# A change to a kernel

A Trainium2 kernel in raw Bass. Each change is traced through the code before it is run; then its result is given, and at the end why.

## The inputs

From the reference program:

~~~python
D_MODEL = 1024
BATCH = 1
SEQ = 512
DEPTH = 2
GRID_W = 64
CTX_LEN = 256
ROPE_BASE = 10000.0
ALPHA = (2 * DEPTH) ** 0.25
BETA = (8 * DEPTH) ** -0.25
N_EVEN = (DEPTH + 1) // 2
N_ODD = DEPTH // 2
Q_BLOCK = 128
EPS = 1e-5
NEG = -1e30
H_MLA = 8
MLA_NOPE = 64
MLA_ROPE = 32
MLA_V = 64
MLA_Q_LORA = 384
MLA_KV_LORA = 256
H_RET = 4
RET_DK = 128
RET_DV = 128
RET_CHUNK = 128
AB_IN = MLA_Q_LORA + MLA_KV_LORA + MLA_ROPE + 2 * H_RET * RET_DK + 2 * H_RET * RET_DV
AB_MIX = H_MLA * MLA_V + H_RET * RET_DV
H_M = 8
M_DK = 64
M_DV = 128
M_CHUNK = 64
CONV_W = 3
M_IN = 2 * H_M * M_DK + 2 * H_M * M_DV + 4 * H_M
M_MIX = H_M * M_DV
D_FF = -(-8 * D_MODEL // (3 * 256)) * 256
kernel_name = 'hybrid_mla_retention_mlstm_dit'
_drawn_inputs = setup_inputs
def setup_inputs(seed: int = 0) -> dict:
    key = jax.random.key(seed)
    ks = jax.random.split(key, 24)
    f32 = jnp.float32
    D = D_MODEL
    def nrm(k, shape, s):
        return s * jax.random.normal(k, shape, f32)
    ret_base = jnp.log1p(-(2.0 ** (-5.0 - jnp.arange(H_RET, dtype=f32))))
    f_lin = jnp.linspace(3.0, 6.0, H_M, dtype=f32)
    zeros_h = jnp.zeros((H_M,), f32)
    gate_base = jnp.stack([zeros_h, f_lin, zeros_h, f_lin])
    return {
        'x': nrm(ks[0], (BATCH, SEQ, D), 1.0),
        'c': nrm(ks[1], (BATCH, D), 1.0),
        'ctx': nrm(ks[2], (BATCH, CTX_LEN, D), 1.0),
        'c_ctx': nrm(ks[3], (D,), 1.0),
        'mod_w': nrm(ks[4], (DEPTH, D, 6 * D), 0.5 * D ** -0.5),
        'mod_b': nrm(ks[5], (DEPTH, 6 * D), 0.02),
        'ln_g': 1.0 + nrm(ks[6], (DEPTH, 2, D), 0.02),
        'ln_b': nrm(ks[7], (DEPTH, 2, D), 0.02),
        'ffn_w_in': nrm(ks[8], (DEPTH, D, 2 * D_FF), D ** -0.5),
        'ffn_w_out': nrm(ks[9], (DEPTH, D_FF, D), BETA * D_FF ** -0.5),
        'ab_w_in': nrm(ks[10], (N_EVEN, D, AB_IN), D ** -0.5),
        'mla_q_norm': 1.0 + nrm(ks[11], (N_EVEN, MLA_Q_LORA), 0.02),
        'mla_w_uq': nrm(ks[12], (N_EVEN, MLA_Q_LORA, H_MLA * (MLA_NOPE + MLA_ROPE)), MLA_Q_LORA ** -0.5),
        'mla_kv_norm': 1.0 + nrm(ks[13], (N_EVEN, MLA_KV_LORA), 0.02),
        'mla_w_ukv': nrm(ks[14], (N_EVEN, MLA_KV_LORA, H_MLA * (MLA_NOPE + MLA_V)), MLA_KV_LORA ** -0.5),
        'ret_log_decay': ret_base * (1.0 + nrm(ks[15], (N_EVEN, 2, H_RET), 0.05)),
        'ab_w_out': nrm(ks[16], (N_EVEN, AB_MIX, D), BETA * AB_MIX ** -0.5),
        'm_w_in': nrm(ks[17], (N_ODD, D, M_IN), D ** -0.5),
        'm_conv_w': nrm(ks[18], (N_ODD, CONV_W, 2 * H_M * M_DK), CONV_W ** -0.5),
        'm_conv_b': nrm(ks[19], (N_ODD, 2 * H_M * M_DK), 0.02),
        'm_gate_b': gate_base[None] + nrm(ks[20], (N_ODD, 4, H_M), 0.1),
        'm_norm_g': 1.0 + nrm(ks[21], (N_ODD, M_MIX), 0.02),
        'm_w_out': nrm(ks[22], (N_ODD, M_MIX, D), BETA * M_MIX ** -0.5),
    }
def setup_inputs(seed=0):
    import zlib
    import numpy as np
    out = dict(_drawn_inputs(seed))
    spreads = {}
    factors = {'ctx': 3.534,
     'c_ctx': 2.898,
     'mod_b': 4.931,
     'mla_q_norm': 8.0,
     'mla_w_uq': 8.0,
     'mla_kv_norm': 8.0,
     'mla_w_ukv': 3.29,
     'ret_log_decay': 3.245,
     'm_conv_b': 8.0,
     'm_norm_g': 8.0}
    for name, (base, spread) in spreads.items():
        noise = np.random.default_rng([zlib.crc32(name.encode()), seed]).standard_normal(out[name].shape)
        drawn = base * np.exp(spread * noise) if base else spread * noise
        out[name] = __import__('jax').numpy.asarray(drawn.astype(out[name].dtype))
    for name, factor in factors.items():
        out[name] = (out[name] * factor).astype(out[name].dtype)
    return out
~~~

## The kernel

This version passes the check below. Parts that the changes do not touch are left out, as marked.

~~~python
from contextlib import ExitStack
import numpy as np
import concourse.bass as bass
from concourse import mybir
F32 = mybir.dt.float32
F32R = mybir.dt.float32r
ALU = mybir.AluOpType
ACT = mybir.ActivationFunctionType
AX = mybir.AxisListType
P = 128
D = 1024
KD = D // P
LAT, CTX = 512, 256
T = LAT + CTX
TT = T // P
LT = LAT // P
# ... lines 17 to 22 left out
DQ = NOPE + ROPE
# ... lines 24 to 27 left out
D_FF = -(-8 * D // (3 * 256)) * 256
# ... lines 29 to 31 left out
UNIT = 1024
# ... lines 33 to 42 left out
V_QN, V_KVN, V_CW, V_CB, V_NG = 80, 83, 85, 109, 117
# ... lines 44 to 47 left out
K_ID, K_ONE, K_RR, K_RM = 0, 128, 256, 384
# ... lines 49 to 87 left out
def build(nc, x, c, ctx, c_ctx, mod_w, mod_b, ln_g, ln_b, ffn_w_in, ffn_w_out, ab_w_in, mla_q_norm, mla_w_uq,
# ... lines 89 to 91 left out
    def sb(name, shape, dt=F32, at=None):
        return (at or es).enter_context(nc.sbuf_tensor(name, shape, dt))
    def under(*specs):
        st = ExitStack()
        r = [sb(name, shape, dt, at=st) for name, shape, dt in specs]
        st.close()
        return r if len(r) > 1 else r[0]
# ... lines 99 to 101 left out
    ident, ones = kc[:, K_ID:K_ID + P], kc[:, K_ONE:K_ONE + P]
    rot_ret, rot_mla = kc[:, K_RR:K_RR + P], kc[:, K_RM:K_RM + P]
    selx = under(("selx", [P, KD, T], F32R))
    xT = sb("xT", [P, KD, T])
    ring = sb("ring", [P, RING, UNIT])
    vcol = sb("vcol", [P, P])
# ... lines 108 to 110 left out
    mrow = sb("mrow", [2, D])
# ... lines 112 to 115 left out
    _, u0 = under(("u0_pad", [P, 4 * T], F32), ("u0", [P, 2, T], F32R))
    _, nx, whi1 = under(("nx_pad", [P, 2 * LAT], F32), ("nx", [P, 2, LAT], F32R), ("whi1", [P, 2, UNIT], F32R))
# ... lines 118 to 122 left out
    ph = phase()
    xin = sb("xin", [P, TT, D], at=ph)
# ... lines 125 to 128 left out
    hx = under(("hx", [P, 2, KD, T], F32R))
    hx_raw = under(("hx_raw", [P, 2, KD, T], F32))
# ... lines 131 to 133 left out
    kh, mtmp = under(("kh", [P, H_MLA, T], F32), ("mtmp", [P, LAT], F32))
# ... lines 135 to 140 left out
    wsp_in0 = under(("wsp_in0", [P, 2, 2, UNIT], F32R))
# ... lines 142 to 144 left out
    ph = phase()
# ... lines 146 to 161 left out
    ph = phase()
    _, wsp_out0 = under(("wsp_out0_pad", [P, 320], F32), ("wsp_out0", [P, 2, 2, UNIT], F32R))
    qh = sb("qh", [P, H_MLA, T], at=ph)
    att = sb("att", [P, TT, H_MLA * MLA_V], at=ph)
    pa, qrope = lnbuf[:, 0:2, :], lnbuf[:, 4:6, :]
    Q_ROPE, Q_NOPE, KV_NOPE, KV_V = 0, H_MLA * ROPE, 0, H_MLA * NOPE
    QG = P // ROPE
    paT = sb("paT", [P, 2, T], at=ph)
    NI = H_MLA * TT
    nmx = sb("nmx", [P, NI], at=ph)
    den = sb("den", [P, 2, NI], at=ph)
# ... lines 173 to 179 stand in the diff
    mk = sb("mk", [P, H_M // 2, T], at=m1)
    wgr, wgf, wg, selr = under(("wgr", [P, KD, 4 * H_M], F32), ("wgf", [P, KD, P], F32), ("wg", [P, 2, KD, P], F32R),
                               ("selr", [P, SEL_W], F32))
    mv = sb("mv", [P, TT, H_M, M_DV + 1], at=m1)
    hlo1 = under(("hlo1", [P, KD, T], F32R))
    hlo1_raw = under(("hlo1_raw", [P, KD, T], F32))
    mo = sb("mo", [P, LT, H_M * M_DV], at=m1)
    qs = sb("qs", [P, 2, 2, LAT], at=m1)
    acol = sb("acol", [P, 2, LT, H_M], at=m1)
    wcol = sb("wcol", [P, 2, TT, H_M], at=m1)
    fcol = sb("fcol", [P, 2, LT, H_M], at=m1)
    negm = lnbuf[:, :, :].rearrange("p a t -> p (a t)")[:, 0:2 * LAT].rearrange("p (d t) -> p d t", d=2)
    ph = phase()
    wlo1 = sb("wlo1", [P, 2, UNIT], F32R, at=ph)
    gb = sb("gb", [P, 1], at=ph)
    qr = under(("qr", [P, 2, LAT], F32))
    cpad = sb("cpad", [P, 2, T + 4], at=ph)
    cacc = sb("cacc", [P, 2, T + 2], at=ph)
    li = sb("li", [P, 2, T], at=ph)
    lf = sb("lf", [P, 2, T], at=ph)
    gt = sb("gt", [P, 2, T], at=ph)
    gbc = sb("gbc", [P, 2, T], at=ph)
    wr = lf
    qx = sb("qx", [P, 2, LAT], F32R, at=ph)
    ph.close()
    ph = phase()
    _, wsp_out1 = under(("wsp_out1_pad", [P, 816], F32), ("wsp_out1", [P, 2, 2, UNIT], F32R))
    pe_ = sb("pe", [P, 2, 2, 2, LAT], at=ph)
    kw = sb("kw", [P, 2, 2, TT, P], at=ph)
    stt_ = sb("states", [P, 2, 2, LT, M_DV + 1], at=ph)
    hbt = sb("hbt", [P, 2, 2, 2, M_DV], at=ph)
    dab = sb("dab", [P, 2, 2, 2], at=ph)
    dcol = sb("dcol", [P, 2, 2, LT], at=ph)
# ... lines 213 to 218 stand in the diff
    hhi = sb("hhi", [P, KD, T], F32R, at=ph)
    hlo_raw = under(("hlo_raw", [P, KD, T], F32))
    hlo = sb("hlo", [P, KD, T], F32R, at=ph)
    ZW = T + 4
    uhi, ulo = under(("uhi", [P, 8, T], F32R), ("ulo", [P, 8, T], F32R))
    zhi, zlo = sb("zhi", [P, KD, ZW], F32R, at=ph), sb("zlo", [P, KD, ZW], F32R, at=ph)
    wsplit = sb("wsplit", [P, RING, 2, UNIT], F32R, at=ph)
    sg = sb("sg", [P, 2, T], at=ph)
    hu = sb("hu", [P, 2, T], at=ph)
    late_c = sb("late_c", [P, 2, 2, 4], at=ph)
    ph.close()
# ... lines 230 to 233 left out
    ph = phase()
    orow = sb("orow", [P, LT, D], at=ph)
    ph.close()
    PS = [es.enter_context(nc.psum_tensor(f"ps{i}", [P, 1024], F32)) for i in range(4)]
    def half(i):
        return PS[i // 2][:, 512 * (i % 2):512 * (i % 2) + 512]
    N_IN0, N_OUT, N_FFN, N_IN1 = 22, KD, sum(2 * nj + KD for _, nj in THIRDS), 24
# ... lines 241 to 248 left out
    for stage, count in STAGES:
        NB[stage], UB[stage], SB[stage] = len(freed_by), u, v
        for _ in range(count):
# ... lines 252 to 259 left out
    for stage, _ in STAGES:
# ... lines 261 to 266 left out
    NT = (T, LAT)
    SEGS = (((0, LAT, 0), (LAT, T, 1)), ((0, LAT, 0),))
    ALL_SEGS = SEGS[0]
# ... lines 270 to 292 left out
    oT_mm, oT_hi, oT_ev, z_ev = sem("oT_mm"), sem("oT_hi"), sem("oT_ev"), sem("z_ev")
# ... lines 294 to 300 left out
    m_o, m_num, mvar, mrstd, mn_done = (sem(s) for s in ("m_o", "m_num", "mvar", "mrstd", "mn_done"))
# ... lines 302 to 310 left out
    NP = H_M // 2
# ... lines 312 to 318 left out
        return PS[2 + i % 2]
    M_SCALE, R_SCALE, A_SCALE = M_DK ** -0.5, RET_D ** -0.5, DQ ** -0.5
    N_ATT = H_MLA * TT
    MLA = [("q_rope", g) for g in range(H_MLA // QG)] + [(kind, i) for kind in ("q_nope", "k_nope") for i in range(H_MLA // 2)] \
        + [("values", i) for i in range(TT // 2)]
    M_MOD = 5
    def mla_pair(m):
        return PS[(0, 2, 1)[m % 3]]
    def op_pair(i):
        return PS[i % 4]
    def ln_pairs(i):
        return (PS[0], PS[1]) if i % 2 else (PS[2], PS[3])
# ... lines 331 to 336 stand in the diff
    @block.sync
    def _(sp):
        def unit(n, dst, src):
            sp.dma_start(dst, src).then_inc(landed[n % RING], 16)
        def slot_free(n):
            if n >= RING:
                direct, i = freed_by[n - RING]
                sp.wait_ge(unit_done if direct else lo_made, i + 1)
        def mod_units(l, g):
            for k in range(KD):
                n = NB[f"mod{l}{g}"] + k
                slot_free(n)
                unit(n, ring[:, n % RING, :], mod_w[l, k * P:(k + 1) * P, g * D:(g + 1) * D])
# ... lines 350 to 441 left out
    def _(pe):
# ... lines 443 to 446 left out
        pe.transpose(half(0)[:, 0:96], brow[0:96, :], ident[0:96, 0:96])
        pe.transpose(half(1)[:, 0:V_ROWS], vrow[0:V_ROWS, :], ident[0:V_ROWS, 0:V_ROWS]).then_inc(vec_T, 1)
# ... lines 449 to 465 left out
        def mod_columns(l, g, pair):
            pe.wait_ge(mod_row, MOD_AT[l, g])
            for b in range(KD):
                mm = pe.transpose(pair[:, 2 * b:2 * b + 2], mrow[0:2, b * P:(b + 1) * P], ident[0:2, 0:2])
# ... lines 470 to 473 left out
        for k in range(KD):
# ... lines 475 to 477 left out
            for t in range(TT):
                mm = pe.transpose(PS[b][:, t * P:(t + 1) * P], xin[:, t, k * P:(k + 1) * P], ident)
# ... lines 480 to 496 left out
        def project(dst, w_hi, w_lo, h_hi, h_lo, first, last, segs):
            for w, h, st, sp_ in ((w_hi, h_hi, first, False), (w_hi, h_lo, False, False), (w_lo, h_hi, False, last)):
                for a, b, _ in segs:
                    mm = pe.matmul(dst[:, a:b], w, h[:, a:b], start=st, stop=sp_)
            return mm
        def rotate(r, bank, mat, src, lo, hi, done, evac):
            if r >= 2:
                pe.wait_ge(evac, r - 1)
            pe.matmul(bank[lo:hi, :], mat[lo:hi, lo:hi], src, start=True, stop=True).then_inc(done, 1)
        def rms_sums(first, count):
            for c in range(first, first + count):
                for a, b, _ in ALL_SEGS:
# ... lines 509 to 514 left out
        def feature_chunk(f, ks):
            hi = DQ if f == 5 else P
            split_unit("in0", f)
            for k in ks:
                if f < 2:
                    pe.wait_ge(input_lo, k + 1)
                w_hi, w_lo = (wsp_in0[:, a, f % 2, k * P:k * P + hi] for a in range(2))
                mm = project(PS[f % 3][0:hi, :], w_hi, w_lo, hx[:, 0, k, :], hx[:, 1, k, :], k == 0, k == KD - 1, ALL_SEGS)
# ... lines 523 to 551 left out
        def token_major(stage, i0, banks, wsp, h_hi, h_lo, ready):
            for q in range(4):
                i = i0 + q
                split_unit(stage, i)
                for k in (2 * q, 2 * q + 1):
                    w_hi, w_lo = (wsp[a][:, i % 2, 512 * (k % 2):512 * (k % 2) + 512] for a in range(2))
                    for t, b in banks:
# ... lines 559 to 561 left out
                        mm = three(half(b), ((h_hi[:, k, cols], w_hi), (h_lo[:, k, cols], w_lo)), k == 0, k == KD - 1)
                mm.then_inc(unit_done, 1)
        in0_parts = ((wsp_in0[:, 0], wsp_in0[:, 1]), hx[:, 0], hx[:, 1])
# ... lines 565 to 573 left out
        def ret_scores(h):
            pe.wait_ge(rope_done, 6 + h)
            for i, (j, seg) in enumerate(RET_TILES):
# ... lines 577 to 581 left out
                a, b, _ = ALL_SEGS[seg]
# ... lines 583 to 615 left out
        for m, (kind, i) in enumerate(MLA):
# ... lines 617 to 631 left out
            else:
                nk, k0 = (KKV, KQ) if kind == "k_nope" else (KQ, 0)
                for k in range(nk):
                    w, c0 = {"q_rope": (wuq, Q_ROPE), "q_nope": (wuq, Q_NOPE), "k_nope": (wukv, KV_NOPE)}[kind]
                    w = w[:, k, c0 + i * P:c0 + (i + 1) * P]
                    for a, b, _ in ALL_SEGS:
# ... lines 638 to 651 left out
        def att_scores(it):
# ... lines 653 to 660 left out
            for a, b, _ in (ALL_SEGS if t < LT else ALL_SEGS[1:]):
                mm = pe.matmul(PS[it % 2][:, a:b], qh[0:DQ, h, t * P:(t + 1) * P], kh[0:DQ, h, a:b], start=True, stop=True)
            mm.then_inc(att_s, 1)
        def att_transpose(it):
# ... lines 665 to 669 left out
            for j in range(0 if t < LT else LT, TT):
                mm = pe.transpose(PS[2][:, j * P:(j + 1) * P], pa[:, it % 2, j * P:(j + 1) * P], ident)
# ... lines 672 to 685 left out
        for i in range(N_ATT + 2):
            if i < N_ATT:
                att_scores(i)
            if i >= 2:
                att_values(i - 2)
            if 1 <= i <= N_ATT:
                att_transpose(i - 1)
            q, k = divmod(i - ATT_MOD_FIRST, ATT_MOD_STEP)
            if 0 <= q < len(ATT_MODS):
                if k == 0:
                    pe.wait_ge(mod_ev, MOD_AT[ATT_MODS[q - 1] if q else (0, 2)])
                if k < KD:
# ... lines 698 to 719 stand in the diff
                for k in range(KD):
# ... lines 721 to 727 stand in the diff
            mod_rows(*first, PS[2], 0, 3)
            ln_sums(i)
            mod_rows(*first, PS[2], 3, KD)
            if second:
                pe.wait_ge(z_ev, z)
                mod_rows(*second, PS[3], 0, 3)
            mod_columns(*first, PS[2])
            if second:
                mod_rows(*second, PS[3], 3, KD)
                mod_columns(*second, PS[3])
            pe.wait_ge(mod_ev, MOD_AT[second or first])
        def ln_sums(i):
            l = i // 2
            for q, (src, ready, count) in enumerate(((s1, ln_sum1, i + 1), (s2, ln_sum2, KD * (i + 1)))):
                pe.wait_ge(ready, count)
                for a, b, _ in SEGS[l]:
                    mm = pe.matmul(ln_pairs(i)[q][:, a:b], ones, src[:, a:b], start=True, stop=True)
                mm.then_inc(ln_mm, 1)
        def ffn(l):
            U, J = FB[l], JB[l]
            z0 = ZB[l] + KD
            for third, (j0, nj) in enumerate(THIRDS):
                def tile(s, k, hi, lo, last):
                    return project(PS[s], w_part(s, 0)[:, k * P:(k + 1) * P], w_part(s, 1)[:, k * P:(k + 1) * P], hi, lo, k == 0, last, SEGS[l])
# ... lines 752 to 800 left out
                with pe.Fori(0, 2) as it:
                    for s in range(4):
                        if s < 2:
                            pe.wait_ge(h_done, J + nj - 1 + s + H_CREDIT)
                        pe.wait_ge(z_ev, it * 4 + (z0 + KD * third + s - 3))
                        pe.wait_ge(lo_made, it * 4 + (U + s + 1))
                        for k in range(nj):
                            if s == 0:
                                pe.wait_ge(ulo_done, J + k + 1)
                            mm = tile(s, k, *hidden(third, k), k == nj - 1)
                        mm.then_inc(ffn_tile, 1)
                U += KD
# ... lines 813 to 819 stand in the diff
            w_hi, w_lo = (w[:, f % 2, k * P:(k + 1) * P] for w in (whi1, wlo1))
            return project(PS[f % 3], w_hi, w_lo, hT1[:, k, :], hlo1[:, k, :], k == 0, k == KD - 1,
                           ALL_SEGS if f >= 4 else ALL_SEGS[:1])
        pe.wait_ge(gate_w, 6)
        for k in range(KD + 2 * LAG):
            if k < KD:
                pe.wait_ge(input_lo, 2 * KD + k + 1)
                mm = project(PS[3], wg[:, 0, k, :], wg[:, 1, k, :], hT1[:, k, :], hlo1[:, k, :], k == 0, k == KD - 1, ALL_SEGS)
                if k == KD - 1:
                    mm.then_inc(gate_mm, 1)
            for f, kf in ((0, k - LAG), (1, k - 2 * LAG)):
                if 0 <= kf < KD:
# ... lines 832 to 843 left out
        in1_parts = ((whi1, wlo1), hT1, hlo1)
# ... lines 845 to 847 left out
        for d in range(2):
            for t in range(LT):
                at = (d * LT + t) * H_M
                pe.transpose(half(7)[:, at:at + H_M], li[0:H_M, d, t * P:(t + 1) * P], ident[0:H_M, 0:H_M])
        pe.wait_ge(floor_ok, 1)
        for d in range(2):
            for t in range(LT):
                at = (2 * LT + d * LT + t) * H_M
                pe.transpose(half(7)[:, at:at + H_M], gbc[0:H_M, d, t * P:(t + 1) * P], ident[0:H_M, 0:H_M])
        pe.wait_ge(wr_exp, 1)
        for d in range(2):
            for t in range(TT):
                at = (4 * LT + d * TT + t) * H_M
                mm = pe.transpose(half(7)[:, at:at + H_M], wr[0:H_M, d, t * P:(t + 1) * P], ident[0:H_M, 0:H_M])
# ... lines 862 to 865 left out
        for k in range(KD):
            split_unit("in1", 16 + k)
            for b in (4, 5, 6, 7, 0, 1, 2, 3):
# ... lines 869 to 871 left out
                mm = three(half(b), ((hT1[:, k, cols], whi1[:, k % 2, c0:c0 + 512]), (hlo1[:, k, cols], wlo1[:, k % 2, c0:c0 + 512])),
                           k == 0, k == KD - 1)
            mm.then_inc(unit_done, 1)
        def key_rows(p):
# ... lines 876 to 880 left out
            for t in range(TT):
                mm = pe.transpose(PS[1][:, t * P:(t + 1) * P], mk[:, p, t * P:(t + 1) * P], ident)
# ... lines 883 to 951 left out
        for p in range(1, NP + 1):
            i = LT * (p - 1)
            if p < NP:
                key_rows(p)
                max_rows(p, 0)
            m_values(i)
            if p < NP:
                query_rows(p)
                max_rows(p, 1)
            m_values(i + 1)
            if p < NP:
                m_scores(p)
            m_values(i + 2)
# ... lines 965 to 971 stand in the diff
        for k in range(KD):
            pe.wait_ge(x_new, k + 1)
            for t in range(LT):
                mm = pe.transpose(PS[t][:, k * P:(k + 1) * P], xT[:, k, t * P:(t + 1) * P], ident)
                if k == KD - 1:
                    mm.then_inc(out_mm, 1)
    @block.scalar
    def _(act):
        steps = 0
        def step(ins):
            nonlocal steps
# ... lines 983 to 985 left out
        rows = [(c[0], V_C, 8), (c_ctx, V_CC, 8), (ln_g.rearrange("l s n -> (l s n)"), V_LG, 32),
                (ln_b.rearrange("l s n -> (l s n)"), V_LB, 32), (mla_q_norm[0], V_QN, KQ), (mla_kv_norm[0], V_KVN, KKV),
                (m_conv_w[0].rearrange("w n -> (w n)"), V_CW, 24), (m_conv_b[0], V_CB, 8), (m_norm_g[0], V_NG, 8)]
        act.dma_start(kc[:, :], consts[:, 0:K_BASE]).then_inc(consts_in, 16)
        for src, at, nr in rows:
# ... lines 991 to 997 left out
        act.activation(scol[:, :], vcol[:, V_C:V_C + 16], ACT.Silu).then_inc(scol_ok, 1)
        def split_high(stage, i, w_hi, width=UNIT):
# ... lines 1000 to 1003 left out
            act.activation(w_hi[:, i % 2, :], ring[:, n % RING, :], ACT.Copy).then_inc(hi_made, 1)
        def next_input(i, hi, raw, scale, bias, ready, first, split=None):
            segs = ALL_SEGS if i < 3 else SEGS[1]
            split_after = {0: (0, 1), 2: (6, 7)}.get(i)
            for k in range(KD):
                act.wait_ge(ready, first + k + 1)
                for a, b, v in segs:
                    ins = act.activation(raw[:, k, a:b], xT[:, k, a:b], ACT.Identity, bias=bias(k, v), scale=scale(k, v))
                ins.then_inc(input_full, 1)
                act.wait_ge(input_full, KD * i + k + 1)
                act.activation(hi[:, k, 0:b], raw[:, k, 0:b], ACT.Copy).then_inc(input_hi, 1)
# ... lines 1015 to 1019 left out
        next_input(0, hx[:, 0], hx_raw[:, 1], lambda k, v: modc[:, 0, 1, k, v:v + 1], lambda k, v: modc[:, 0, 0, k, v:v + 1],
                   xT_ev, 0,
                   lambda i: split_high("in0", i, wsp_in0[:, 0]))
        def strips(h):
            b, lgf, lgb = h % 2, h, H_RET + h
            act.wait_ge(strip_in, 2 * h + 1)
            act.activation(strip[:, b, 0:REL_W], strip[:, b, 0:REL_W], ACT.Exp, scale=lgc[:, 0, lgf:lgf + 1])
            act.activation(strip[:, b, REL_W:], rel[:, 0:S2_W], ACT.Exp, scale=lgc[:, 0, lgf:lgf + 1], bias=lgc[:, 2, lgf:lgf + 1])
            act.activation(stripb, stripb, ACT.Exp, scale=lgc[:, 1, lgb:lgb + 1]).then_inc(strip_exp, 1)
            act.wait_ge(strip_in, 2 * h + 2)
            act.activation(stripb[:, 0:S2_W], rel[:, 0:S2_W], ACT.Exp, scale=lgc[:, 1, lgb:lgb + 1],
                           bias=lgc[:, 3, lgb:lgb + 1]).then_inc(strip_exp, 1)
        def inverse_rms(i, k):
            act.wait_ge(rms_mm, i + 1)
            act.activation(rms[:, i, :], PS[3][:, 0:T], ACT.Ln, scale=1.0 / (k * P), bias=epsc[:, :]).then_inc(rms_ln, 1)
            act.wait_ge(rms_ln, i + 1)
            act.activation(rms[:, i, :], rms[:, i, :], ACT.Exp, scale=-0.5).then_inc(rms_ready, 1)
        act.wait_ge(eps_ok, 1)
        for f in range(NF):
# ... lines 1039 to 1049 left out
            act.activation(dst, src, ACT.Copy).then_inc(ip_ev, 1)
# ... lines 1051 to 1059 left out
        for i in range(3):
            act.activation(rv[:, 2 * i:2 * i + 2, :], PS[i][:, :].rearrange("p (t d) -> p t d", t=2), ACT.Copy).then_inc(ip_ev, 1)
# ... lines 1062 to 1066 left out
        def ret_copy(h):
            act.wait_ge(ret_o, h + 1)
            for seg, (a, b) in enumerate(((0, LT), (LT, TT))):
                ins = act.activation(rv[:, a:b, h * RET_D:(h + 1) * RET_D],
                                     half(4 + 2 * (h % 2) + seg)[:, 0:(b - a) * P].rearrange("p (t d) -> p t d", d=P), ACT.Copy)
# ... lines 1072 to 1078 left out
        for m, (kind, i) in enumerate(MLA):
            if m == 3:
                act.wait_ge(ret_var, 1)
                step(act.activation(rrs[:, :], rmv[:, :, 1], ACT.Ln, bias=epsc[:, :]))
                act.activation(rrs[:, :], rrs[:, :], ACT.Exp, scale=-0.5).then_inc(ret_rstd, 1)
            act.wait_ge(mp_mm, m + 1)
            pair = mla_pair(m)
            if kind == "q_rope":
                ins = act.activation(qrope[:, i, :], pair[:, 0:T], ACT.Copy, scale=A_SCALE)
            elif kind == "values":
                ins = act.activation(va[:, 2 * i:2 * i + 2, :], pair[:, :].rearrange("p (t d) -> p t d", t=2), ACT.Copy)
            else:
                dst, scale = (qh, A_SCALE) if kind == "q_nope" else (kh, 1.0)
                for j in range(2):
                    ins = act.activation(dst[0:NOPE, 2 * i + j, :], pair[NOPE * j:NOPE * (j + 1), 0:T], ACT.Copy, scale=scale)
# ... lines 1094 to 1101 left out
        def att_copy(it):
# ... lines 1103 to 1105 left out
            act.activation(paT[:, it % 2, 0:LAT], PS[2][:, 0:LAT], ACT.Copy).then_inc(att_tA, 1)
# ... lines 1107 to 1111 left out
        def ln_square(i, m):
# ... lines 1113 to 1117 left out
            act.activation(sq[:, m % 2, 0:NT[l]], xT[:, m, 0:NT[l]], ACT.Square).then_inc(ln_sq, 1)
        def layer_norm(i):
            l, nt = i // 2, NT[i // 2]
# ... lines 1121 to 1123 left out
            act.activation(lnm[:, 0:nt], sums, ACT.Copy, scale=1.0 / D)
            act.activation(s1[:, 0:nt], sums, ACT.Square, scale=1.0 / D).then_inc(ln_mean, 1)
            act.wait_ge(ln_var, i + 1)
            step(act.activation(lnr[:, 0:nt], s2[:, 0:nt], ACT.Ln))
            act.activation(lnr[:, 0:nt], lnr[:, 0:nt], ACT.Exp, scale=-0.5).then_inc(ln_rstd, 1)
        def from_norm(i, hi, raw, split):
            act.wait_ge(gains_ok, i + 1)
            next_input(i + 1, hi, raw, lambda k, v: gain[:, i, 0, k, v:v + 1], lambda k, v: gain[:, i, 1, k, v:v + 1],
                       ln_norm, KD * i, split)
        def late_high(l, m):
            act.wait_ge(z_ev, ZB[l] + m + 1)
            for a, b, v in SEGS[l]:
                ins = act.activation(zhi[:, m, a:b], xT[:, m, a:b], ACT.Copy, scale=gain[:, 2 * l, 0, m, v:v + 1])
            ins.then_inc(z_hi, 1)
        def ffn_split(l, u, s, width, n_of):
            act.wait_ge(landed[(NB[f"ffn{l}"] + s) % RING], n_of)
            if not isinstance(u, int) or u - 3 + TILE_CREDIT > 0:
                act.wait_ge(ffn_tile, u + (TILE_CREDIT - 3))
# ... lines 1142 to 1157 stand in the diff
                    split_high(f"out{l}", m + 2, w_hi)
                else:
                    ffn_split_static(l, m + 2 - KD, UNIT)
                if m == 0:
                    act.wait_ge(gains_ok, 2 * l + 1)
                late_high(l, m)
                ln_square(2 * l, m)
            act.wait_ge(unit_done, UB[f"out{l}"] + KD)
            ffn_split_static(l, 2, UNIT)
            ffn_split_static(l, 3, UNIT)
            layer_norm(2 * l)
        def ffn(l):
            nt, first = NT[l], NB[f"ffn{l}"]
# ... lines 1171 to 1174 left out
            def late_silu(j):
                act.wait_ge(late_gate, 2 * l + j + 1)
                for a, b, v in SEGS[l]:
                    ins = act.activation(sg[:, j, a:b], sg[:, j, a:b], ACT.Silu, bias=late_c[:, j, 1, 2 * v + 1:2 * v + 2])
                ins.then_inc(silu_done, 1)
            def late_u(j):
                act.wait_ge(h_done, JB[l] + j + 1 + H_CREDIT)
                act.activation(hidden(0, j)[0][:, 0:nt], hu[:, j, 0:nt], ACT.Copy).then_inc(uhi_done, 1)
# ... lines 1183 to 1193 left out
            for third, (j0, nj) in enumerate(THIRDS):
# ... lines 1195 to 1198 left out
                def high(it, jj):
# ... lines 1200 to 1202 left out
                    act.activation(dst, hu[:, jj, 0:nt], ACT.Copy).then_inc(uhi_done, 1)
# ... lines 1204 to 1213 left out
                        v = V + 4 * last + 2 * jj + q + 2
                        split_static(v, UNIT if jj == 0 else nj * P)
                    silu(last, jj)
                    high(last, jj)
                V += 2 * nj
                for m in range(KD):
                    if m + 2 < KD:
                        split_static(V + m + 2, nj * P)
                    elif third < 2:
                        split_static(V + m + 2, UNIT)
                    if third == 2:
                        ln_square(2 * l + 1, m)
# ... lines 1226 to 1232 stand in the diff
        for g in range(4):
            act.dma_start(gb[32 * g:32 * g + H_M, :], m_gate_b[0, g].unsqueeze(1)).then_inc(gate_in, 16)
        act.dma_start(selr[0:NROW, :], consts[0:NROW, K_SEL:K_SEL + SEL_W]).then_inc(gate_in, 16)
        from_norm(1, hT1, hlo1_raw, lambda i: split_high("in1", i, whi1))
        act.wait_ge(gate_in, 16 * 6)
        split_high("in1", 2, whi1)
        act.wait_ge(gate_mm, 1)
        for g, dst in enumerate((li, gt, li, gt)):
            act.activation(dst[0:H_M, g // 2, :], PS[3][32 * g:32 * g + H_M, 0:T], ACT.Identity,
                           bias=gb[32 * g:32 * g + H_M, :]).then_inc(gate_ev, 1)
        def conv_in(f):
            if f >= 2:
# ... lines 1245 to 1250 left out
            ins = act.activation(cpad[:, f % 2, 1:1 + LAT], PS[f % 3][:, 0:LAT], ACT.Copy)
            if f >= 4:
                ins = act.activation(cpad[:, f % 2, LAT + 3:T + 3], PS[f % 3][:, LAT:T], ACT.Copy)
            ins.then_inc(f_ev, 1)
        def conv_out(f):
            act.wait_ge(conv_done, f + 1)
            bias = vcol[:, V_CB + f:V_CB + f + 1]
# ... lines 1258 to 1274 left out
        act.activation(gbc[0:H_M, :, 0:LAT], gbc[0:H_M, :, 0:LAT], ACT.Exp, scale=-1.0).then_inc(floor_ok, 1)
# ... lines 1276 to 1282 left out
        act.activation(qx[0:H_M, :, :], qr[0:H_M, :, :], ACT.Copy).then_inc(qx_hi, 1)
        act.wait_ge(rows_ok, 1)
        act.activation(nx[0:H_M, :, :], negm[0:H_M, :, :], ACT.Copy).then_inc(nx_hi, 1)
        act.activation(selx[0:NROW, 0:SEL_W // (T - LAT), LAT:T], selr[0:NROW, :].rearrange("p (k n) -> p k n", n=T - LAT),
                       ACT.Copy).then_inc(sel_ok, 1)
        pairs = ((0, 1, 2), (3, 0, 1))
        for g in range(2):
            for i in range(10 + 4 * g, 14 + 4 * g):
                split_high("in1", i, whi1)
            for i, b in enumerate(pairs[g]):
                for q in range(2):
                    ins = act.activation(mv[:, 2 * i + q, 4 * g:4 * g + 4, 0:M_DV],
                                         half(2 * b + q).rearrange("p (h d) -> p h d", h=4), ACT.Copy)
# ... lines 1296 to 1299 left out
        for t in (2, 3, 0, 1):
            act.activation(mo[:, t, :], PS[t][:, :], ACT.Sigmoid).then_inc(vg_ev, 1)
        act.wait_ge(tr_ev, 3)
        def m_inverse_std(i):
# ... lines 1304 to 1306 left out
            act.activation(mrs[:, cols], mrs[:, cols], ACT.Exp, scale=-0.5).then_inc(mrstd, 1)
# ... lines 1308 to 1313 left out
                for c in range(LT):
                    cols = slice(c * P, (c + 1) * P)
                    ins = act.activation(pe_[:, p % 2, b, d, cols], half(d)[:, cols], ACT.Exp, bias=acol[:, d, c, h:h + 1])
                ins.then_inc(mexp, 1)
        m_exps(0, 0)
        m_exps(0, 1)
        for p in range(1, NP + 1):
            i = LT * (p - 1)
            if p < NP:
                m_exps(p, 0)
            if p >= 2:
                m_inverse_std(p - 2)
# ... lines 1326 to 1332 stand in the diff
            g, b = V_LG + KD * 3 + k, V_LB + KD * 3 + k
            act.activation(xT[:, k, 0:LAT], xT[:, k, 0:LAT], ACT.Identity, bias=vcol[:, b:b + 1],
                           scale=vcol[:, g:g + 1]).then_inc(x_new, 1)
        for t in (0, 2):
            act.wait_ge(out_mm, t + 1)
            act.activation(orow[:, t, :], PS[t][:, :], ACT.Copy).then_inc(out_ev[t % 2], 1)
    @block.vector
    def _(dve):
        steps = 0
        def step(ins):
            nonlocal steps
            steps += 1
# ... lines 1345 to 1351 left out
        dve.tensor_copy(vcol[:, 0:V_ROWS], half(1)[:, 0:V_ROWS]).then_inc(vec_ev, 1)
# ... lines 1353 to 1381 left out
        def low_chunk(i, k, hi, lo, raw):
            n = T if i < 3 else LAT
            dve.wait_ge(input_hi, KD * i + k + 1)
            dve.tensor_tensor(lo[:, k, 0:n], raw[:, k, 0:n], hi[:, k, 0:n].bitcast(F32), ALU.subtract).then_inc(input_lo, 1)
        for k in range(KD):
            low_chunk(0, k, hx[:, 0], hx[:, 1], hx_raw[:, 1])
        def gains(i):
            l, g0 = ((0, 3), (1, 0), (1, 3))[i]
            for v in range(2):
                sc, sh = modc[:, l, g0 + 1, :, v], modc[:, l, g0, :, v]
                dve.tensor_tensor(gain[:, i, 0, :, v], sc, vcol[:, V_LG + KD * i:V_LG + KD * (i + 1)], ALU.mult)
                step(dve.tensor_tensor(gain[:, i, 1, :, v], sc, vcol[:, V_LB + KD * i:V_LB + KD * (i + 1)], ALU.mult))
                ins = dve.tensor_tensor(gain[:, i, 1, :, v], gain[:, i, 1, :, v], sh, ALU.add)
            ins.then_inc(gains_ok, 1)
        dve.tensor_scalar(again[:, :], vcol[:, V_LG:V_LG + 64], ALPHA, None, ALU.mult)
# ... lines 1397 to 1400 left out
        for c in range(KQ + KKV):
            i = 0 if c < KQ else 1
            dve.wait_ge(rms_ready, i + 1)
            dve.scalar_tensor_tensor(cqkv[:, c, :], cqkv[:, c, :], vcol[:, V_QN + c:V_QN + c + 1], rms[:, i, :],
                                     ALU.mult, ALU.mult).then_inc(cq_norm, 1)
        def rope(r, bank, X, tab, tmp, lo, hi, mm, ev, done):
            dve.wait_ge(mm, r + 1)
            dve.tensor_tensor(tmp[lo:hi, :], bank[lo:hi, :], tab[lo:hi, 1, :], ALU.mult).then_inc(ev, 1)
            step(dve.tensor_tensor(X, X, tab[lo:hi, 0, :], ALU.mult))
            dve.tensor_tensor(X, X, tmp[lo:hi, :], ALU.add).then_inc(done, 1)
# ... lines 1411 to 1439 left out
        def ret_weigh(h):
            if h >= 2:
                dve.wait_ge(ret_o, h - 1)
            for i, (j, seg) in enumerate(RET_TILES):
                s = 8 * h + i
                dve.wait_ge(ret_s, s + 1)
                a, b, _ = ALL_SEGS[seg]
# ... lines 1447 to 1524 left out
        def z_update(l, g, m, pair):
            for a, b, v in SEGS[l]:
# ... lines 1527 to 1529 left out
        def ln_sum(i, m, z):
            nt = NT[i // 2]
# ... lines 1532 to 1540 left out
        def layer_norm(i, parts=None, mod=None, mod2=None, between=None):
            nt = NT[i // 2]
            dve.wait_ge(ln_mm, 2 * i + 2)
            dve.wait_ge(ln_mean, i + 1)
            step(dve.scalar_tensor_tensor(s2[:, 0:nt], ln_pairs(i)[1][:, 0:nt], 1.0 / D, s1[:, 0:nt], ALU.mult, ALU.subtract))
# ... lines 1546 to 1574 left out
        def late_low(l, m):
            dve.wait_ge(z_hi, KD * l + m + 1)
            for a, b, v in SEGS[l]:
# ... lines 1578 to 1580 left out
        def late_tile(l, j, g, dst):
            nt, nc_ = NT[l], 2 * (2 - l)
# ... lines 1583 to 1589 left out
            dve.wait_ge(ffn_tile, FT[l] + 2 * j + 2 + TILE_CREDIT)
            late_tile(l, j, 1, sg[:, j, :]).then_inc(late_gate, 1)
        def late_values(l, j):
            dve.wait_ge(uhi_done, JB[l] + j - 1 + U_CREDIT)
            step(late_tile(l, j, 0, hu[:, j, :]))
        def late_product(l, j):
            dve.wait_ge(silu_done, JB[l] + j + 1)
            for a, b, v in SEGS[l]:
                ins = dve.scalar_tensor_tensor(hu[:, j, a:b], hu[:, j, a:b], late_c[:, j, 0, 2 * v + 1:2 * v + 2], sg[:, j, a:b],
                                               ALU.add, ALU.mult)
            ins.then_inc(h_done, 1)
        def late_rest(l, j):
# ... lines 1602 to 1616 stand in the diff
                g_at, b_at = NT[l] + 2 * v, NT[l] + 2 * v + 1
                g_, b_ = gain[:, 2 * l, 0, :, v], gain[:, 2 * l, 1, :, v]
                step(dve.tensor_scalar(zhi[:, :, g_at], g_, -1.0, None, ALU.mult))
                step(dve.tensor_copy(zhi[:, :, b_at], b_))
                dve.scalar_tensor_tensor(zlo[:, :, g_at], g_, -1.0, zhi[:, :, g_at].bitcast(F32), ALU.mult, ALU.subtract)
                ins = dve.tensor_tensor(zlo[:, :, b_at], b_, zhi[:, :, b_at].bitcast(F32), ALU.subtract)
            ins.then_inc(z_cols, 1)
            for m in range(KD):
                dve.wait_ge(unit_done, UB[f"out{l}"] + m + 1)
                dve.wait_ge(xa_done, KD * 2 * l + m + 1)
                z_update(l, 2, m, op_pair(m))
                if m >= 1:
                    late_low(l, m - 1)
                    ln_sum(2 * l, m - 1, ZB[l] + m)
            late_low(l, KD - 1)
            ln_sum(2 * l, KD - 1, ZB[l] + KD)
            parts = {3: late_gates, 4: late_values, 5: late_product, 7: late_rest}
            layer_norm(2 * l, (hhi, hlo, hlo_raw), between=lambda k: parts[k](l, 0) if k in parts else None)
            for part in (late_gates, late_values, late_product, late_rest):
                part(l, 1)
        def ffn(l):
            nt = NT[l]
            V, J, z0 = 0, JB[l], ZB[l] + KD
            for third, (j0, nj) in enumerate(THIRDS):
                with dve.Fori(0 if third else 1, nj // 2) as it:
                    for jj in range(2):
# ... lines 1643 to 1647 left out
                        hi = uhi[:, bass.ds(j, 1), 0:nt].rearrange("p a t -> p (a t)")
                        lo = ulo[:, bass.ds(j, 1), 0:nt].rearrange("p a t -> p (a t)")
                        dve.tensor_tensor(lo, hu[:, jj, 0:nt], hi.bitcast(F32), ALU.subtract).then_inc(ulo_done, 1)
# ... lines 1651 to 1653 left out
                    if third == 0:
                        dve.wait_ge(xa_done, KD * (2 * l + 1) + m + 1)
                    else:
                        dve.wait_ge(z_ev, z0 + KD * (third - 1) + m + 1)
                    z_update(l, 5, m, PS[m % 4])
                    if third == 2 and m >= 1:
                        ln_sum(2 * l + 1, m - 1, z0 + 2 * KD + m)
                V += KD
                J += nj
            ln_sum(2 * l + 1, KD - 1, z0 + 3 * KD)
            if l == 0:
# ... lines 1665 to 1671 stand in the diff
        dve.scalar_tensor_tensor(g_, z_, -1.0, z_, ALU.mult, ALU.min).then_inc(ls_in, 1)
        def conv(f):
            w = LAT if f < 4 else T + 2
            dve.wait_ge(f_ev, f + 1)
            if f >= 2:
                dve.wait_ge(silu_ev, f - 1)
            y = cacc[:, f % 2, 0:w]
            def tap(i):
                return vcol[:, V_CW + 8 * i + f:V_CW + 8 * i + f + 1]
            step(dve.tensor_scalar(y, cpad[:, f % 2, 1:1 + w], tap(1), None, ALU.mult))
            step(dve.scalar_tensor_tensor(y, cpad[:, f % 2, 0:w], tap(0), y, ALU.mult, ALU.add))
# ... lines 1683 to 1770 left out
        def m_denominators(i):
# ... lines 1772 to 1783 left out
            for b in range(2):
                at = 512 * b + M_DV + 1
                cols_ = slice((2 * p + b) * M_DV, (2 * p + b + 1) * M_DV)
                ins = dve.scalar_tensor_tensor(hb[:, c, cols_], out_bank(i)[:, at:at + M_DV], dd[:, b, 1:2], hbt[:, i % 2, b, 0, :],
                                               ALU.mult, ALU.add)
            ins.then_inc(m_num, 1)
        def m_stats(i):
            p, c = divmod(i, LT)
            dve.wait_ge(m_num, i + 1)
            for h in (2 * p, 2 * p + 1):
                ins = dve.bn_stats(mst[:, h * LT + c, :], hb[:, c, h * M_DV:(h + 1) * M_DV])
# ... lines 1795 to 1803 left out
        for p in range(1, NP + 1):
            i = LT * (p - 1)
            if p < NP:
# ... lines 1807 to 1811 left out
            if p < NP:
# ... lines 1813 to 1815 left out
            if p < NP:
# ... lines 1817 to 1819 left out
            if p < NP:
                m_states(p)
            m_denominators(i + 3)
            m_stats(i + 2)
        step(m_stats(LT * NP - 1))
        m_aggregate(NP - 1)
        dve.wait_ge(mrstd, NP)
        for h in (H_M - 2, H_M - 1):
            for t in range(LT):
                j = h * LT + t
                dst = hb[:, t, h * M_DV:(h + 1) * M_DV]
                ins = dve.tensor_scalar(dst, dst, mmv[:, j, 0:1], mrs[:, j:j + 1], ALU.subtract, ALU.mult)
        step(ins)
        cols = slice((H_M - 2) * M_DV, H_M * M_DV)
# ... lines 1834 to 1840 stand in the diff
            dve.tensor_copy(orow[:, t, :], PS[t][:, :]).then_inc(out_ev[t % 2], 1)
    @block.gpsimd
    def _(pool):
        def scale_chunk(k):
            pool.wait_ge(input_full, k + 1)
            pool.tensor_scalar(xT[:, k, 0:T], xT[:, k, 0:T], ALPHA, None, ALU.mult).then_inc(xa_done, 1)
        def residual_chunk(i, k):
            nt = NT[(i + 1) // 2]
            pool.wait_ge(input_full, KD * (i + 1) + k + 1)
            pool.tensor_scalar(xT[:, k, 0:nt], xT[:, k, 0:nt], again[:, KD * i + k:KD * i + k + 1],
                               again[:, 32 + KD * i + k:32 + KD * i + k + 1], ALU.mult, ALU.add).then_inc(xa_done, 1)
        def layer_norm(i):
            nt = NT[i // 2]
# ... lines 1854 to 1856 left out
        def split_low(stage, i, w_hi, w_lo):
            n = NB[stage] + i
            pool.wait_ge(hi_made, SB[stage] + i + 1)
            pool.tensor_tensor(w_lo[:, i % 2, :], ring[:, n % RING, :], w_hi[:, i % 2, :].bitcast(F32),
# ... lines 1861 to 1865 left out
        def out_projection(l, wsp):
            split_low(f"out{l}", 0, wsp[:, 0], wsp[:, 1])
            split_low(f"out{l}", 1, wsp[:, 0], wsp[:, 1])
            for m in range(KD):
                if m + 2 < KD:
                    split_low(f"out{l}", m + 2, wsp[:, 0], wsp[:, 1])
                else:
                    ffn_low(l, FB[l] + m + 2 - KD + 1, m + 2 - KD, UNIT)
                ln_sum(2 * l, m)
            for v in (2, 3):
                ffn_low(l, FB[l] + v + 1, v, UNIT)
            layer_norm(2 * l)
        def ln_sum(i, m):
            nt = NT[i // 2]
# ... lines 1880 to 1885 left out
        def ffn(l):
            def low(u, s, width):
                ffn_low(l, u, s, width)
            full = sum(2 * nj + KD for _, nj in THIRDS[:2]) + 2 * THIRDS[2][1]
# ... lines 1890 to 1915 left out
        out_projection(0, wsp_out0)
# ... lines 1917 to 1951 left out
        def m_normalise(p):
            pool.wait_ge(mrstd, p + 1)
            for h in (2 * p, 2 * p + 1):
                for t in range(LT):
                    j = h * LT + t
                    dst = hb[:, t, h * M_DV:(h + 1) * M_DV]
# ... lines 1958 to 1961 left out
            pool.tensor_tensor(mo[:, :, cols], mo[:, :, cols], hb[:, :, cols], ALU.mult).then_inc(mn_done, 1)
        m_select(0, 0)
        m_select(0, 1)
        for p in range(1, NP + 1):
            i = LT * (p - 1)
            if p < NP:
                m_select(p, 0)
            if p < NP:
# ... lines 1970 to 1972 left out
        out_projection(1, wsp_out1)
# ... lines 1974 to 1978 left out
def kernel(**inputs):
# ... lines 1980 to 1990 left out
    args.append(nc.dram_tensor("out", (1, LAT, D), F32, kind="ExternalOutput").ap())
# ... lines 1992 to 1994 left out
~~~

## The check

Each version is built for the chip and then run in the instruction-level simulator with its race detector on. The run must end, and the outputs must be finite and agree with the reference within bounds. A version can fail by a data race, a semaphore race, a deadlock, NaN or inf, wrong values, a read of memory that it has not written, or a refusal by the build. The simulator fills memory that was never written with NaN and refuses most reads of bytes that still belong to an earlier tile. The race detector takes semaphore waits and drains, with what follows from them, as order. Queue order serves between TensorE's matmuls and transposes, except in the row-tile case below; on another engine it does not order a compute instruction's write after an earlier compute instruction's read, whatever the distance. It also counts as data races, when nothing orders them, two engines on one PSUM bank and 32-partition quadrant, reads included; two matmuls from different row tiles of one tiling mode into one bank and quadrant; and two Pool instructions in which different Q7 cores both read or both write the same 16 partitions, the cores being counted from each operand's start partition. A wait on an engine's compute instruction covers its earlier compute instructions. Most reads of SBUF or PSUM bytes last written under another tensor's name are refused, padding included.

## Change 1, to the kernel above

~~~diff
--- before.py
+++ after.py
@@ -173,7 +173,8 @@
     ph.close()
     m0.close()
     m1 = phase()
-    hb = under(("hb", [P, LT, D], F32))
+    oT_a, hb = under(("oT_a", [P, KD // 2, LAT], F32R), ("hb", [P, LT, D], F32))
+    _, oT_c = under(("oT_c_pad", [P, KD // 2 * LAT], F32), ("oT_c", [P, 2, LAT], F32R))
     hT1 = sb("hT1", [P, KD, T], F32R, at=m1)
     hlo_out1 = under(("hlo_out1", [P, KD, LAT], F32R))
     mq = sb("mq", [P, H_M // 2, LAT], at=m1)
@@ -213,6 +214,7 @@
     mst = sb("mst", [P, LT * H_M, 6], at=ph)
     mmv = sb("mmv", [P, LT * H_M, 2], at=ph)
     mrs = sb("mrs", [P, LT * H_M], at=ph)
+    oT_b = sb("oT_b", [P, 2, LAT], F32R, at=ph)
     ph.close()
     m1.close()
     ph = phase()
@@ -331,6 +333,10 @@
     def lat_items(it):
         return (it // TT) * LT + min(it % TT + 1, LT)
     LAG = 2
+    def out_hi(l, c):
+        return hx[:, 0, c, :] if l == 0 else (oT_a[:, c, :] if c < 4 else (oT_b, oT_c)[c // 2 - 2][:, c % 2, :])
+    def oT_bank(l, c):
+        return op_pair(c) if l == 0 else half(c)
     NORM_ENDS = (2, 4, 6, 8)
     SUB_DVE, LEAD = KD - 2, 3
     block = es.enter_context(nc.Block())
@@ -698,22 +704,26 @@
                     mod_rows_stacked(*ATT_MODS[q], half(7), k, k + 1)
                 if k == ATT_MOD_STEP - 1:
                     mod_columns(*ATT_MODS[q], half(7))
-        def out_projection(l, source, h_hi, h_lo, wsp):
-            for c in range(KD):
-                if c >= 4:
+        def turn_chunk(l, c, source):
+            for t in range(NT[l] // P):
+                mm = pe.transpose(oT_bank(l, c)[:, t * P:(t + 1) * P], source(c, t), ident)
+            mm.then_inc(oT_mm, 1)
+        def m_source(c, t):
+            return mo[:, t, c * P:(c + 1) * P]
+        def out_projection(l, source, h_lo, wsp):
+            for c in range(0 if l == 0 else 4, KD):
+                if l == 0 and c >= 4:
                     pe.wait_ge(oT_ev, KD * l + c - 3)
-                if l == 1 and c < 2:
-                    pe.wait_ge(mn_done, NP - 1 + c)
-                if l == 1 and c == 2:
+                if l == 1 and c == 4:
                     pe.wait_ge(m_num, LT * NP)
+                if l == 1 and c % 2 == 0:
+                    pe.wait_ge(mn_done, c // 2 + 1)
                 if l == 0 and c == 3:
                     pe.wait_ge(mod_ev, MOD_AT[ATT_MODS[-1]])
-                for t in range(NT[l] // P):
-                    mm = pe.transpose(op_pair(c)[:, t * P:(t + 1) * P], source(c, t), ident)
-                mm.then_inc(oT_mm, 1)
+                turn_chunk(l, c, source)
             for m in range(KD):
                 if m < 4:
-                    pe.wait_ge(oT_ev, KD * l + 5 + m)
+                    pe.wait_ge(oT_ev, KD * l + (5 + m if l == 0 else 2 * m + 1))
                 else:
                     pe.wait_ge(z_ev, ZB[l] + m - 3)
                 split_unit(f"out{l}", m)
@@ -721,7 +731,7 @@
                     if m == 0:
                         pe.wait_ge(oT_ev, KD * l + k + 1)
                     w_hi, w_lo = (wsp[:, a, m % 2, k * P:(k + 1) * P] for a in range(2))
-                    mm = project(op_pair(m), w_hi, w_lo, h_hi[:, k, :], h_lo[:, k, :], k == 0, k == KD - 1, SEGS[l])
+                    mm = project(op_pair(m), w_hi, w_lo, out_hi(l, k), h_lo[:, k, :], k == 0, k == KD - 1, SEGS[l])
                 mm.then_inc(unit_done, 1)
         def ln_with_mod(i, z, first, second=None):
             pe.wait_ge(z_ev, z - 1)
@@ -813,7 +823,7 @@
                 J += nj
         pe.wait_ge(att_n, N_ATT)
         out_projection(0, lambda c, t: att[:, t, c * P:(c + 1) * P] if c < 4 else rg[:, t, (c - 4) * P:(c - 3) * P],
-                       hx[:, 0], hx[:, 1], wsp_out0)
+                       hx[:, 1], wsp_out0)
         ffn(0)
         ln_with_mod(1, ZB[1], (1, 2), (1, 3))
         def m_chunk(f, k):
@@ -965,7 +975,12 @@
             if p < NP:
                 m_updates(p)
             m_values(i + 3)
-        out_projection(1, lambda c, t: mo[:, t, c * P:(c + 1) * P], hT1, hlo_out1, wsp_out1)
+            if p == NP:
+                for c in range(4):
+                    if c % 2 == 0:
+                        pe.wait_ge(mn_done, c // 2 + 1)
+                    turn_chunk(1, c, m_source)
+        out_projection(1, m_source, hlo_out1, wsp_out1)
         ffn(1)
         ln_sums(3)
         pe.wait_ge(ln_rstd, 4)
@@ -1142,16 +1157,16 @@
             act.activation(w_part(s, 0)[:, 0:width], ring[:, (NB[f"ffn{l}"] + s) % RING, 0:width], ACT.Copy).then_inc(hi_made, 1)
         def ffn_split_static(l, v, width):
             ffn_split(l, FT[l] + v, v % 4, width, 16 * ((NB[f"ffn{l}"] + v) // RING + 1))
-        def out_projection(l, hT, w_hi):
+        def out_projection(l, w_hi):
             nt = NT[l]
             split_high(f"out{l}", 0, w_hi)
             split_high(f"out{l}", 1, w_hi)
             for c in range(KD):
                 act.wait_ge(oT_mm, KD * l + c + 1)
                 if l == 0:
-                    ins = act.activation(hT[:, c, 0:nt], op_pair(c)[:, 0:nt], ACT.Copy)
+                    ins = act.activation(out_hi(l, c)[:, 0:nt], op_pair(c)[:, 0:nt], ACT.Copy)
                 else:
-                    ins = act.activation(hT[:, c, 0:nt], op_pair(c)[:, 0:nt], ACT.Copy, scale=vcol[:, V_NG + c:V_NG + c + 1])
+                    ins = act.activation(out_hi(l, c)[:, 0:nt], oT_bank(l, c)[:, 0:nt], ACT.Copy, scale=vcol[:, V_NG + c:V_NG + c + 1])
                 ins.then_inc(oT_hi, 1)
             for m in range(KD):
                 if m + 2 < KD:
@@ -1226,7 +1241,7 @@
                 V += KD
                 J += nj
             layer_norm(2 * l + 1)
-        out_projection(0, hx[:, 0], wsp_out0[:, 0])
+        out_projection(0, wsp_out0[:, 0])
         ffn(0)
         act.wait_ge(lo_made, SB["in1"])
         act.dma_start(wgr[:, :, :], m_w_in[0].rearrange("(k p) n -> p k n", p=P)[:, :, C_MG:C_MG + 4 * H_M]).then_inc(gate_in, 16)
@@ -1326,7 +1341,7 @@
             if p < NP:
                 m_exps(p, 1)
         m_inverse_std(NP - 1)
-        out_projection(1, hT1, wsp_out1[:, 0])
+        out_projection(1, wsp_out1[:, 0])
         ffn(1)
         for k in range(KD):
             act.wait_ge(ln_norm, KD * 3 + k + 1)
@@ -1602,15 +1617,15 @@
             nt, (hi, lo) = NT[l], hidden(0, j)
             dve.wait_ge(uhi_done, JB[l] + j + 1 + U_CREDIT)
             dve.tensor_tensor(lo[:, 0:nt], hu[:, j, 0:nt], hi[:, 0:nt].bitcast(F32), ALU.subtract).then_inc(ulo_done, 1)
-        def out_projection(l, in_hi, in_lo):
+        def out_projection(l, in_lo):
             nt = NT[l]
             for c in range(KD):
                 dve.wait_ge(oT_hi, KD * l + c + 1)
-                hi = in_hi[:, c, 0:nt].bitcast(F32)
+                hi = out_hi(l, c)[:, 0:nt].bitcast(F32)
                 if l == 0:
                     ins = dve.tensor_tensor(in_lo[:, c, 0:nt], op_pair(c)[:, 0:nt], hi, ALU.subtract)
                 else:
-                    ins = dve.scalar_tensor_tensor(in_lo[:, c, 0:nt], op_pair(c)[:, 0:nt], vcol[:, V_NG + c:V_NG + c + 1], hi,
+                    ins = dve.scalar_tensor_tensor(in_lo[:, c, 0:nt], oT_bank(l, c)[:, 0:nt], vcol[:, V_NG + c:V_NG + c + 1], hi,
                                                    ALU.mult, ALU.subtract)
                 ins.then_inc(oT_ev, 1)
             for v in range(2 - l):
@@ -1665,7 +1680,7 @@
                 layer_norm(1, (hT1, hlo1, hlo1_raw), (1, 2), (1, 3))
             else:
                 layer_norm(3)
-        out_projection(0, hx[:, 0], hx[:, 1])
+        out_projection(0, hx[:, 1])
         ffn(0)
         dve.wait_ge(gate_ev, 4)
         z_, g_, b_ = gt[0:H_M, :, :], gbc[0:H_M, :, :], lf[0:H_M, :, :]
@@ -1834,7 +1849,7 @@
         dve.wait_ge(mn_done, NP - 1)
         dve.tensor_tensor(mo[:, :, cols], mo[:, :, cols], hb[:, :, cols], ALU.mult).then_inc(mn_done, 1)
         gains(2)
-        out_projection(1, hT1, hlo_out1)
+        out_projection(1, hlo_out1)
         ffn(1)
         for t in (1, 3):
             dve.wait_ge(out_mm, t + 1)
~~~

### Trace

1. The hunks in order.
- Allocation: `oT_a` [P,4,512] lies ahead of `hb`. `oT_c` [P,2,512] sits behind an 8 KiB pad. Both come from `under`.
- `oT_b` [P,2,512] is a real allocation after `mrs`.
- `out_hi` and `oT_bank` choose the operand per chunk and the bank per chunk.
- PE: `turn_chunk` and `m_source` are new. Layer 1's chunk loop starts at 4, with new waits on `mn_done` and `m_num`; the new `oT_ev` wait is in the projection loop. `project` takes `out_hi(l, k)`.
- PE: layer 1's chunks 0 to 3 are transposed after the last `m_values(i + 3)`.
- ACT and DVE: evacuation goes from `oT_bank` to `out_hi`. The call signatures follow.

2. Byte layout from the m1 base (offset 0).
- `oT_a` takes 4·512·4 = 8192 bytes, 0–8192. `hb` takes 16384, 8192–24576. `oT_c` takes 8192–12288.
- `hT1` really owns 8·768·4 = 24576 bytes, 0–24576. All three overlays therefore fit inside it exactly, and `hlo_out1` still starts at 24576.
- `hb` used to cover 0–16384, so 16384–24576 is newly overlaid.

3. Does `hb` or `oT_a` overwrite `hT1` while it is still read? PE's last reads of `hT1` are the in1 matmuls, up to `hlo1[:, k, cols]` for units 16 to 23. They come ahead of every `m_values` on the PE queue. DVE's `m_denominators` reads `out_bank(i)`, so it follows `m_values`. ACT writes `oT_a` only after `act.wait_ge(oT_mm, KD * l + c + 1)`, an increment on a later PE instruction. DVE's reads of `hT1` in `low_chunk` precede PE's matmuls through `input_lo`. The bytes are dead in both cases.

4. `oT_c` aliases `hb[:, 0, :]`, row 0 of every head.
- The first write is ACT at c=6, waiting for `oT_mm` 8+7 = 15. PE raises that after `pe.wait_ge(mn_done, c // 2 + 1)` with value 4.
- The fourth increment is on DVE's last product, `mo[:, :, cols] * hb[:, :, cols]`, which follows `dve.wait_ge(mn_done, NP - 1)`. Pool's three `hb` products carry increments 1 to 3.
- Every `hb` reader is thus finished before `oT_c` is written.

5. `mn_done` values. Pair p covers columns 256p to 256p+255, that is chunks 2p and 2p+1. The waits are c=0→1, c=2→2, c=4→3, c=6→4. Each names the pair that holds those columns of `mo`. Pool alone makes 1 to 3, and DVE makes 4 after waiting for 3, so no other increment can meet an earlier value.

6. `oT_b` placement.
- m1 real tensors: 24576+8192+12288+24768+16384+8192+256+384+256 = 95296.
- Second phase before `oT_b`: 16384+12288+8256+4096+32+64+768+256+128 = 42272. So `oT_b` is about 137568–141664.
- The first phase totals 8192+4+6176+6160+24576+4096 = 49204, which reaches about 144500. The stack peak does not grow.

7. Does `oT_b` land on something live? Its bytes were `gbc` (about 134288–140432) and the start of `qx` (about 140432 on). The old second phase stopped short of `qx`, so `qx` may be used inside the pair loop as a matmul operand. The last such call, `query_rows(p)`, is at p=3. ACT writes `oT_b` at c=4 after `oT_mm` 13, behind it on PE. DVE's uses of `qx` are in hidden lines, but the `qx_hi` step belongs to row preparation before the loop. On the FFN side, `v % 4` and the loop's stride of four suggest four ring slots, so the overlap there is `hu`. `late_values` writes `hu` after all eight `unit_done`, when PE has finished with `oT_b`.

8. Other FFN aliases. `zhi` and `zlo` start at 49152 and 73856, covering parts of `mv` and `mo`. DVE writes their extra columns only after its chunk loop has passed `oT_hi` 16, so every transpose has read `mo`. `hhi` covers `oT_a` and `oT_c`, but `layer_norm(2 * l, ...)` follows the last `z_update` and so the last `unit_done`.

9. PSUM banks for the early transposes. `half(0)` to `half(3)` are the four banks of `PS[0]` and `PS[1]`, one chunk of 4·128 = 512 columns each. Old chunk 0 waited for `mn_done` 3; chunks 0 and 1 now need 1, chunks 2 and 3 need 2. Can ACT's `m_exps(3, 1)` still be reading `half(0)` or `half(1)`? The wait ahead of chunks 0 and 1 is for `mn_done` 1, which Pool raises in `m_normalise(0)`, at p=2; that does not need `m_exps(3, 1)`, so that wait does not close it.

10. Another path closes it. `m_values(12)` to `m_values(15)` come before `turn_chunk` on PE, and they use the pair-3 exponentials in `pe_` for both heads. `m_exps` produces those and signals `mexp`. The waits inside `m_values` are hidden, but without one the matmuls would already read unordered data. DVE's reads of `PS[1]` for keys and states come before `m_denominators(12)` in its program. `m_values(14)` reuses `PS[2]`, which DVE reads in `m_denominators(12)`, so that reuse has to wait for `m_num`. Both readers finish first, as far as printed lines show.

11. Chunks 4 to 7 use `half(4)` to `half(7)`, the out banks `PS[2 + i % 2]`. `pe.wait_ge(m_num, LT * NP)` = 16 at c=4 covers DVE's last read. All eight chunks have separate banks, so dropping `oT_ev` between transposes leaves nothing unguarded.

12. Projection reuse.
- `SEGS[1]` is `(0, LAT, 0)` only, so `op_pair(m)` writes one bank, `half(2m)`.
- The wait is 8+2m+1: m=0→9 (chunk 0), m=1→11 (chunk 2), m=2→13 (chunk 4), m=3→15 (chunk 6).
- At m=0, k=0 the matmul writes `half(0)` while ACT or DVE may read `half(1)`. The Trainium skill's PSUM page describes banks as separate RAMs, with a collision only within one bank and quadrant.
- k=7 waits for 16, so every low part exists by then. m=4 waits for `z_ev` of m=0, which frees `half(0)`.

13. Evacuation operands. ACT writes chunk c to `oT_a` for c<4, `oT_b` for 4 and 5 (index 0), and `oT_c` for 6 and 7 (index 1). DVE reads the same `out_hi` after `oT_hi`, and PE after `oT_ev`. DVE has one PSUM input, as before. F32R slices are written by ACT and bitcast for DVE, the same types as `hT1`. For l=0 every name resolves to the old `hx[:, 0]` and `op_pair`.

14. Could PE block itself? Early chunks wait on Pool's `mn_done` 1 and 2, which depend on `mrstd` from ACT's loop and not on later PE work. DVE's fourth increment needs `mrstd` 4, from `m_inverse_std(NP - 1)`, which precedes ACT's `out_projection(1, ...)`. No cycle appears.

15. Weighing up: no fault was followed to failure. The riskiest new access is the early write of `PS[0]` and `PS[1]` under weaker `mn_done` waits. It is closed by the preceding `m_values(i + 3)`, which needs all the exponentials and states, though its waits are unprinted. Next is `oT_c` over `hb`, closed by `mn_done` 4. The forecast is a pass.

Verdict before the run: it passes the check (chance of passing: 84 in 100).

### Result

The version passed the check. It also gave the right result on a Trainium2 chip.

## Why change 1 passed

A near version read memory that it had not written, or went out of bounds:

~~~text
RuntimeError: Attempt to read data for sbuf tensor oT_b (id: 73) accessed memory that's potentially conflicting with
  - zlo (line 93, 
~~~

From that version to this one:

~~~diff
--- before.py
+++ after.py
@@ -175,4 +175,5 @@
     m1 = phase()
     oT_a, hb = under(("oT_a", [P, KD // 2, LAT], F32R), ("hb", [P, LT, D], F32))
+    _, oT_c = under(("oT_c_pad", [P, KD // 2 * LAT], F32), ("oT_c", [P, 2, LAT], F32R))
     hT1 = sb("hT1", [P, KD, T], F32R, at=m1)
     hlo_out1 = under(("hlo_out1", [P, KD, LAT], F32R))
@@ -185,5 +186,4 @@
     hlo1_raw = under(("hlo1_raw", [P, KD, T], F32))
     mo = sb("mo", [P, LT, H_M * M_DV], at=m1)
-    oT_b = under(("oT_b", [P, KD // 2, LAT], F32R))
     qs = sb("qs", [P, 2, 2, LAT], at=m1)
     acol = sb("acol", [P, 2, LT, H_M], at=m1)
@@ -215,4 +215,5 @@
     mmv = sb("mmv", [P, LT * H_M, 2], at=ph)
     mrs = sb("mrs", [P, LT * H_M], at=ph)
+    oT_b = sb("oT_b", [P, 2, LAT], F32R, at=ph)
     ph.close()
     m1.close()
@@ -334,5 +335,5 @@
     LAG = 2
     def out_hi(l, c):
-        return hx[:, 0, c, :] if l == 0 else (oT_a, oT_b)[c // 4][:, c % 4, :]
+        return hx[:, 0, c, :] if l == 0 else (oT_a[:, c, :] if c < 4 else (oT_b, oT_c)[c // 2 - 2][:, c % 2, :])
     def oT_bank(l, c):
         return op_pair(c) if l == 0 else half(c)
~~~

The easiest place to break was where the new copy of chunks 4 to 7 lives while all eight layer-1 projections read it. The near version put `oT_b` under `qs`, at bytes 86208–94400 from the m1 base. `zlo` covers 73856–98560. DVE writes `zlo[:, :, g_at]` and `zlo[:, :, b_at]` (columns 512 and 513) right after its chunk loop: row 4's columns start at 88256, inside chunk 5, and row 5's at 91344, inside chunk 6. PE reads those chunks in every later m, so the read met `zlo`'s bytes. The message names `oT_b` and `zlo`; the exact instruction pair is likely, not named.

Here `oT_b = sb("oT_b", [P, 2, LAT], F32R, at=ph)` starts at 95296 + 42272 = 137568, past `zlo`. With four ring slots (RING is not printed), `sg` ends at 137472 and `hu` covers the bytes; `late_values` writes `hu` only after the eighth `unit_done`. Chunks 6 and 7 go to `oT_c` at 8192–12288, over `hb` row 0 and later under `hhi`. `mn_done` 4 ends the `hb` reads, and `hhi` is written after the last projection. The deciding rule, that most reads of bytes last written under another tensor's name are refused, is the check's, seen in the message.

The trace in hindsight. The forecast was right. Steps 6 and 7 decided it by placing `oT_b` at 137568 and leaving only `hu` over it; steps 4 and 8 did the same for `oT_c`. Step 8 gave `zlo`'s start, 73856, but did not set its end, 98560, against `oT_b`, so the near version's hazard was excluded only by implication. Step 15 ranked the early bank writes as riskiest; the near run points to placement instead.

Step 7 guessed four ring slots and rested on unprinted DVE uses of `qx`. Steps 9 and 10 left the waits inside `m_values` unseen. The pass, also right on a chip, settles those doubts for this version as run.

To carry over. When an operand is moved to an overlay that must live through a later stage, add up its bytes against every tensor which that stage writes before the operand's last read, extra columns included.
